# A change to a kernel

A Trainium2 kernel in raw Bass. Each change is traced through the code before it is run; then its result is given, and at the end why.

## The inputs

From the reference program:

~~~python
D_MODEL = 1024
BATCH = 1
SEQ = 512
DEPTH = 2
D_MIX = D_MODEL
ATT_HEADS = 8
ATT_HEAD_DIM = 64
ATT_WIDTH = ATT_HEADS * ATT_HEAD_DIM
MLSTM_HEADS = 4
MLSTM_HEAD_DIM = 128
MLSTM_WIDTH = MLSTM_HEADS * MLSTM_HEAD_DIM
Q_RANK = 256
N_IDX_HEADS = 8
IDX_DIM = 64
INDEX_TOPK = 256
Q_BLOCK = 128
MLSTM_CHUNK = 64
CONV_WIDTH = 4
FFN_HIDDEN = -(-8 * D_MODEL // (3 * 256)) * 256
ROPE_THETA = 10000.0
EPS = 1e-6
IN_SPLITS = (Q_RANK, ATT_WIDTH, ATT_WIDTH, IDX_DIM, N_IDX_HEADS,
             MLSTM_WIDTH, MLSTM_WIDTH, MLSTM_WIDTH, MLSTM_WIDTH, MLSTM_HEADS, MLSTM_HEADS)
IN_COLS = sum(IN_SPLITS)
HEAD_DIM = 64
NSA_HEADS = 8
NSA_KV_HEADS = 2
NSA_GROUP = NSA_HEADS // NSA_KV_HEADS
SB_HEADS = 8
CMP_BLOCK = 32
CMP_STRIDE = 16
SLC_BLOCK = 64
SLC_TOPK = 16
WINDOW = 512
WIN_QBLOCK = 128
SLC_QCHUNK = 64
SB_QBLOCK = 128
D_FF = 2816
CONV_WIDTH_2 = 3
RMS_EPS = 1e-6
NEG_INF = -1e30
FORCE_BONUS = 1e4
NSA_WIDTH = NSA_HEADS * HEAD_DIM
KV_WIDTH = NSA_KV_HEADS * HEAD_DIM
def setup_inputs(seed=0):
    out = dict(first_inputs(seed))
    for name, value in second_inputs(seed + 1).items():
        if name != "x":
            out[name + "_2"] = value
    return out
def setup_inputs(seed=0):
    import zlib
    import numpy as np
    out = dict(_drawn_inputs(seed))
    spreads = {}
    factors = {'conv_b': 8.0,
     'b_igate': 64.0,
     'mlstm_out_norm': 2.816,
     'ck_pe_2': 34.662,
     'ck_b1_2': 64.0,
     'cv_pe_2': 8.0,
     'cv_b1_2': 8.0,
     'g_post_mix_2': 2.807,
     'g_pre_ffn_2': 2.709,
     'conv_b_2': 5.125,
     'g_post_ffn_2': 3.806}
    for name, (base, spread) in spreads.items():
        noise = np.random.default_rng([zlib.crc32(name.encode()), seed]).standard_normal(out[name].shape)
        drawn = base * np.exp(spread * noise) if base else spread * noise
        out[name] = jnp.asarray(drawn.astype(out[name].dtype))
    for name, factor in factors.items():
        out[name] = (out[name] * factor).astype(out[name].dtype)
    return out
~~~

## The kernel

This version passes the check below. Parts that the changes do not touch are left out, as marked.

~~~python
from contextlib import ExitStack, contextmanager
import concourse.bass as bass
import numpy as np
from concourse import mybir
F32 = mybir.dt.float32
F32R = mybir.dt.float32r
I32 = mybir.dt.int32
ALU = mybir.AluOpType
ACT = mybir.ActivationFunctionType
AX_X = mybir.AxisListType.X
P = 128
T = 512
D = 1024
KD = D // P
NT = T // P
LAYERS = 2
STREAM_SEM, FIRST_SEM = 193, 200
# ... lines 18 to 22 left out
HEADS = 8
HD = 64
MH = 4
MD = 128
QR = 256
TOPK = T // 4
NCMP = (T - 32) // 16 + 1
CB = 32
NEG = -1e30
TAKEN = -3e38
# ... lines 33 to 36 left out
C_ID, C_ROT, C_CAUSAL, C_ONES, C_SEL, C_FREQ, C_CMP = 0, 128, 256, 768, 896, 1408, 1409
C_COLS = 1409 + NT * 32
A_PRE, A_POST, A_FPRE, A_FPOST, A_BMOD, A_QN, A_CW, A_CB, A_AN, A_MN, A_BI, A_BF = (
# ... lines 40 to 47 left out
        sems = [ctx.enter_context(nc.semaphore(n, num=FIRST_SEM + k)) for k, n in enumerate(names)]
        with nc.Block() as block:
            yield (block, *sems)
        first = STREAM_SEM if run_ends else FIRST_SEM
# ... lines 52 to 54 left out
        self.nc, self.at, self.end = nc, base, base + size
# ... lines 56 to 61 left out
class Signal:
    def __init__(self, eng, sem):
        self.eng, self.sem, self.n = eng, sem, 0
    def __call__(self, ins):
        self.n += 1
        ins.then_inc(self.sem, 1)
        self.eng.wait_ge(self.sem, self.n)
# ... lines 69 to 72 left out
    def __init__(self, mem, w, base, total, sems, width=lambda t: SLOT):
        self.m, self.w, self.base, self.total, self.width = mem, w, base, total, width
# ... lines 75 to 97 left out
    def heads(self, act, t0, t1):
        for t in range(t0, min(t1, self.total)):
            self.head(act, t // RING, t % RING, self.width(t))
# ... lines 101 to 107 left out
def build(nc, a, out):
# ... lines 109 to 127 left out
    m.col = fixed("col", [P, 32])
# ... lines 129 to 131 left out
    m.sq = fixed("sq", [P, 2, T])
    m.acc = fixed("acc", [P, T])
    m.tmp = fixed("tmp", [P, 2, T])
    ident = m.cst[:, C_ID:C_ID + P]
# ... lines 136 to 138 left out
    ps = [nc.alloc_psum_tensor(f"bank{i}", [P, T], F32) for i in range(8)]
    def causal(tb):
        return m.cst[:, C_CAUSAL + (NT - 1 - tb) * P:C_CAUSAL + T]
# ... lines 142 to 184 left out
    def junction(tag, post=None, pre=None, ahead=None):
        names = ("sum_ready", "root_ready", "x_ready", "square_ready", "square_used", "xsum_ready",
                 "xroot_ready", "scaled_ready", "h_head_ready", "order", "act_order")
        with phase(nc, *names) as (block, sum_ready, root_ready, x_ready, square_ready, square_used,
                                   xsum_ready, xroot_ready, scaled_ready, head_ready, order, act_order):
            A = m.col[:, 0:8]
# ... lines 191 to 318 left out
    def gate_up(tag, s, conv):
# ... lines 320 to 323 left out
        with phase(nc, "gate_base", "up_base", "gate_conv", "gate_act", "hid_ready", "pair_free",
                   "order") as (block, *sems):
# ... lines 326 to 355 left out
            def _(act):
                def body(i, first=False):
                    for j in range(RING):
                        s.head(act, i + j // 2, (j + 2) % RING)
                        pair = j // 2
                        if conv:
# ... lines 362 to 365 left out
                            act.activation(dst[:, pair, :], ps[j][:], ACT.Identity,
                                           bias=m.pc[:, bass.ds(i * 2 + (B_CB + cb + pair), 1)],
                                           scale=m.pc[:, bass.ds(i * 2 + (B_CW + 88 + cb + pair), 1)])\
# ... lines 369 to 382 left out
            def _(dve):
                STEPS = 5 if conv else 2
# ... lines 385 to 387 left out
                        def step(ins):
                            cnt[0] += 1
                            ins.then_inc(order, 1)
                            dve.wait_ge(order, i * (2 * STEPS) + (pair * STEPS + cnt[0]))
# ... lines 392 to 420 left out
    def run(w, base, total, width=lambda t: SLOT):
# ... lines 422 to 477 left out
    def in_products1(s):
# ... lines 479 to 484 left out
        for t, (kind, c) in enumerate(kinds):
# ... lines 486 to 493 left out
        for r, (t, _, _) in enumerate(ropes):
            rope_of.setdefault(t, []).append(r)
        uses = [0] * 8
        before = {}
        for t, (kind, c) in enumerate(kinds):
# ... lines 499 to 509 left out
        with phase(nc, *free_names, "latent_sq", "latent_sum", "latent_root", "latent_ready",
# ... lines 511 to 569 left out
            def _(act):
# ... lines 571 to 574 left out
                for t, (kind, c) in enumerate(kinds):
                    s.heads(act, t + 2, t + 3)
                    act.wait_ge(s.slot_done, t + 1)
                    bank = ps[t % 4]
# ... lines 579 to 596 left out
                    if kind == "conv":
                        act.activation(qk[:, c, :], bank[:], ACT.Identity, bias=m.pc[:, A_CB + c:A_CB + c + 1],
                                       scale=m.pc[:, A_CW + 24 + c:A_CW + 25 + c]).then_inc(conv_base, 1)
# ... lines 600 to 611 left out
            def _(dve):
                step = Signal(dve, order)
                def rope(r):
                    _, bank, dst = ropes[r]
# ... lines 616 to 620 left out
                    dve.wait_ge(bank_free[bank], freed[bank])
                    dve.tensor_tensor(dst, m.tmp[:, 0, :], m.tmp[:, 1, :], ALU.add).then_inc(rope_done, 1)
                    dve.wait_ge(rope_done, r + 1)
                freed = [0] * 8
                for t, (kind, c) in enumerate(kinds):
                    if t == 5:
                        dve.wait_ge(latent_root, 1)
                        dve.reciprocal(m.acc[:], m.acc[:]).then_inc(bank_free[4], 1)
# ... lines 629 to 637 left out
                        dve.sem_inc(latent_ready, 1)
                    for r in rope_of.get(t, ()):
                        rope(r)
                    bank = ps[t % 4]
                    if kind == "conv":
# ... lines 643 to 652 left out
                        dve.sem_inc(bank_free[t % 4], 1)
# ... lines 654 to 679 left out
    def mixer1():
# ... lines 681 to 685 left out
        with phase(nc, *names) as (block, *sems):
            (gate_abs, gate_log, gate_sums, m_exp, rows_turned, cols_ready, peak_row, peak_used, mscore,
             arg_ready, decay, weight_ready, masked, mout, mout_copied, iscore, irelu, irelu_used, sel_ready,
             score, soft_in, weights, turned, turned_copied, pv, out_copied, root_in, root, norm_ready,
             feat_turned, feat_used, order, aorder, porder) = sems
            wi_col = small[:, 0:32]
            bm_col = small[:, 32:64]
            mxs, nmx = small[:, 64:96], small[:, 96:128]
            den, root_c = small[:, 128:160], small[:, 160:192]
# ... lines 695 to 698 left out
            items = [(tb, h) for tb in range(NT) for h in range(HEADS)]
            def attend(pe):
                def scores(i):
                    tb, h = items[i]
                    if i >= 3:
                        pe.wait_ge(soft_in, i - 2)
                    r = slice(64 * (h % 2), 64 * (h % 2) + 64)
                    w_ = (tb + 1) * P
                    pe.matmul(ps[i % 3][:, 0:w_], qT[r, h // 2, tb * P:(tb + 1) * P], kT[r, h // 2, 0:w_],
                              start=True, stop=True).then_inc(score, 1)
                def turn(i):
                    tb, h = items[i]
                    pe.wait_ge(weights, i + 1)
                    if i >= 2:
                        pe.wait_ge(turned_copied, i - 1)
                    for kb in range(tb + 1):
                        ins = pe.transpose(ps[3 + i % 2][:, kb * P:(kb + 1) * P],
                                           pr[:, i % 3, kb * P:(kb + 1) * P], ident)
                    ins.then_inc(turned, 1)
                def values(i):
                    tb, h = items[i]
                    pe.wait_ge(turned_copied, i + 1)
                    if h == 0 and tb >= 2:
                        pe.wait_ge(out_copied, tb - 1)
                    for kb in range(tb + 1):
                        ins = pe.matmul(ps[5 + tb % 2][:, h * HD:(h + 1) * HD], pt[:, i % 2, kb * P:(kb + 1) * P],
                                        va[:, kb, h * HD:(h + 1) * HD], start=(kb == 0), stop=(kb == tb))
                    ins.then_inc(pv, 1)
                N = len(items)
# ... lines 728 to 734 left out
            def square_root(act, g):
                act.wait_ge(root_in, g + 1)
                n_ = MH if g < NT else HEADS
                act.activation(root_c[:, 0:n_], root_c[:, 0:n_], ACT.Sqrt, bias=m.eps[:, 0:1],
                               scale=1.0 / (MD if g < NT else HD)).then_inc(root, 1)
# ... lines 740 to 745 left out
            def mweight(dve, n, wready):
                h, sb = mitems[n]
# ... lines 748 to 754 left out
            def rescale(dve, step, rin, nready, g, src, dst, col, n_, d_, r2):
                bc = lambda c: c.unsqueeze(2).to_broadcast([P, n_, d_])
# ... lines 757 to 763 left out
            def finish(dve, step, ocop, rin, nready, tb):
                dve.wait_ge(pv, HEADS * (tb + 1))
                r_ = small[:, 216:224]
                step(dve.reciprocal(r_, den[:, HEADS * tb:HEADS * (tb + 1)]))
                src = ps[5 + tb % 2][:].rearrange("p (h d) -> p h d", h=HEADS)
                dst = att_n[:, tb, :].rearrange("p (h d) -> p h d", h=HEADS)
                ocop(dve.tensor_tensor(dst, src, r_.unsqueeze(2).to_broadcast([P, HEADS, HD]), ALU.mult))
                sq_ = m.sq[:, 0, :].rearrange("p (h d) -> p h d", h=HEADS)
                step(dve.tensor_tensor(sq_, dst, dst, ALU.mult))
                rin(dve.tensor_reduce(root_c[:, 0:HEADS], sq_, AX_X, ALU.add))
                dve.wait_ge(root, NT + tb + 1)
                step(dve.reciprocal(small[:, 224:232], root_c[:, 0:HEADS]))
                nready(dve.tensor_tensor(dst, dst, small[:, 224:232].unsqueeze(2).to_broadcast([P, HEADS, HD]),
                                         ALU.mult))
            @block.tensor
            def _(pe):
# ... lines 780 to 797 left out
                for h in range(MH):
# ... lines 799 to 802 left out
                    for sb in range(NT):
# ... lines 804 to 806 left out
                        pe.matmul(ps[n % 2][:, 0:T - sb * P], qk[:, 4 + h, sb * P:(sb + 1) * P],
                                  qk[:, h, sb * P:T], start=True, stop=True).then_inc(mscore, 1)
# ... lines 809 to 825 left out
                for g in range(2 * NT):
                    pe.wait_ge(norm_ready, g + 1)
                    if g:
                        pe.wait_ge(feat_used, g)
# ... lines 830 to 832 left out
                    ins.then_inc(feat_turned, 1)
            @block.scalar
            def _(act):
# ... lines 836 to 838 left out
                act.activation(lf_row[:], lf_row[:], ACT.Ln, bias=1.0).then_inc(gate_log, 1)
                act.wait_ge(gate_sums, 1)
                act.activation(f_row[:], f_row[:], ACT.Exp, scale=-1.0).then_inc(m_exp, 1)
# ... lines 842 to 854 left out
                def soften(i):
                    tb, h = items[i]
                    act.wait_ge(soft_in, i + 1)
                    if i >= 3:
                        act.wait_ge(turned, i - 2)
                    w_ = (tb + 1) * P
                    act.activation(pr[:, i % 3, 0:w_], sc[:, i % 2, 0:w_], ACT.Exp, bias=nmx[:, i:i + 1],
                                   scale=HD ** -0.5, accum_out=den[:, i:i + 1]).then_inc(weights, 1)
                def copy_turned(i):
                    tb, h = items[i]
                    act.wait_ge(turned, i + 1)
                    if i >= 2:
                        act.wait_ge(pv, i - 1)
                    w_ = (tb + 1) * P
                    act.activation(pt[:, i % 2, 0:w_], ps[3 + i % 2][:, 0:w_], ACT.Copy).then_inc(turned_copied, 1)
                N = len(items)
# ... lines 871 to 888 left out
            def _(dve):
                step = Signal(dve, order)
                S = lambda sem: Signal(dve, sem)
                sums, cols, args, wready, iused, sready = (S(x) for x in (
                    gate_sums, cols_ready, arg_ready, weight_ready, irelu_used, sel_ready))
                sin_, ocop, rin, nready, fused = (S(x) for x in (soft_in, out_copied, root_in, norm_ready,
# ... lines 895 to 942 left out
                for i, (tb, h) in enumerate(items):
                    w_ = (tb + 1) * P
                    dve.wait_ge(score, i + 1)
# ... lines 946 to 954 left out
                for g in range(2 * NT):
                    tb = g % NT
                    dve.wait_ge(feat_turned, g + 1)
# ... lines 958 to 977 left out
    q2 = mz("q2", [P, 4, T])
# ... lines 979 to 983 left out
    kct, vct = mz("kct", [P, 32]), mz("vct", [P, P])
# ... lines 985 to 994 left out
    def in_products2(s):
# ... lines 996 to 1003 left out
        uses, before = [0] * 8, {}
        for t, (kind, c) in enumerate(kinds):
# ... lines 1006 to 1015 left out
        with phase(nc, *free_names, "unrotated_ready", "rotated_ready", "rope_done", "plain_done",
                   "windows_ready", "hidden_ready", "second_done", "order", "aorder", run_ends=True) as (block, *sems):
            bank_free = sems[0:8]
            (unrotated_ready, rotated_ready, rope_done, plain_done, windows_ready, hidden_ready, second_done,
             order, aorder) = sems[8:]
# ... lines 1021 to 1028 left out
            def _(pe):
# ... lines 1030 to 1034 left out
                for t, (kind, c) in enumerate(kinds):
# ... lines 1036 to 1051 left out
                    elif kind == "compress":
                        kv, q_ = c // 4, c % 4
# ... lines 1054 to 1077 left out
            def _(act):
                for t, (kind, c) in enumerate(kinds):
                    s.heads(act, t + 2, t + 3)
                    act.wait_ge(s.slot_done, t + 1)
                    bank = ps[t % 4]
                    if kind == "rope":
# ... lines 1084 to 1086 left out
                        act.activation(rawb2[:], bank[:], ACT.Copy).then_inc(unrotated_ready, 1)
                    if kind == "plain":
                        act.activation(c, bank[:], ACT.Copy).then_inc(bank_free[t % 4], 1)
                    if kind == "merge":
                        act.activation(gm[:, c, :], bank[:], ACT.Sigmoid).then_inc(bank_free[t % 4], 1)
                    if kind == "compress" and c % 4 == 3:
                        kv = c // 4
                        act.activation(hc[kv], ps[4 + kv][:, 0:32], ACT.Gelu_apprx_tanh,
                                       bias=m.pc[:, B_B1K + kv:B_B1K + kv + 1]).then_inc(hidden_ready, 1)
            @block.vector
            def _(dve):
                step = Signal(dve, order)
                for t, (kind, c) in enumerate(kinds):
                    if kind == "rope":
                        r = rope_of[t]
                        dve.wait_ge(unrotated_ready, r + 1)
                        step(dve.tensor_tensor(m.tmp[:, 0, :], rawb2[:], m.cos[:], ALU.mult))
                        dve.wait_ge(rotated_ready, r + 1)
                        step(dve.tensor_tensor(m.tmp[:, 1, :], ps[t % 4][:], m.sin[:], ALU.mult))
                        dve.sem_inc(bank_free[t % 4], 1)
                        dve.tensor_tensor(c, m.tmp[:, 0, :], m.tmp[:, 1, :], ALU.add).then_inc(rope_done, 1)
                        dve.wait_ge(rope_done, r + 1)
                    if kind in ("value", "svalue") and c == 3:
                        dve.wait_ge(s.slot_done, t + 1)
                        for tb in range(NT):
                            dst = vsw[:, tb, :] if kind == "value" else sv2[:, tb, :]
                            nw = VSW if kind == "value" else T
                            dve.tensor_copy(dst, ps[4 + tb][:, 0:nw]).then_inc(bank_free[4 + tb], 1)
                        dve.wait_ge(bank_free[4 + NT - 1], 1 if kind == "value" else 2)
                    if t == 9:
                        dve.wait_ge(bank_free[1], 2)
                        win = m.tmp[:].rearrange("p a (j n) -> p (a j) n", n=32)
                        for kv, src in enumerate((kc, vc)):
                            pe_col = m.pc[:, B_PEK + CB * kv:B_PEK + CB * (kv + 1)]
                            step(dve.memset(m.tmp[:], 0.0))
                            for half in range(2):
                                j0 = 16 * half
                                view = src[:, j0:j0 + 16 * NCMP].rearrange("p (n j) -> p j n", j=16)
                                step(dve.tensor_tensor(
                                    win[:, j0:j0 + 16, 0:NCMP], view,
                                    pe_col[:, j0:j0 + 16].unsqueeze(2).to_broadcast([P, 16, NCMP]), ALU.add))
                            step(dve.tensor_copy(peh[kv][:], win))
                            step(dve.tensor_tensor(pel[kv][:], win, peh[kv][:].bitcast(F32), ALU.subtract))
                            dve.sem_inc(windows_ready, 1)
                dve.wait_ge(second_done, 1)
# ... lines 1132 to 1196 stand in the diff
                        q_, k_ = sq2[r, h // 2, tb * P:(tb + 1) * P], sk2[r, h // 2, 0:w_]
# ... lines 1198 to 1239 stand in the diff
                    for c in range(4):
                        ins = pe.transpose(ps[g % 2][:, c * P:(c + 1) * P], src[:, c * P:(c + 1) * P], ident)
# ... lines 1242 to 1388 stand in the diff
                    src = ps[g % 2][:].rearrange("p (c t) -> p c t", c=4)
                    c0 = 0 if g < NT else 4
                    ts_ = slice(tb * P, (tb + 1) * P)
                    step(dve.tensor_copy(m.hh[:, c0:c0 + 4, ts_], src))
                    fused(dve.tensor_tensor(m.hl[:, c0:c0 + 4, ts_], src, m.hh[:, c0:c0 + 4, ts_].bitcast(F32),
                                            ALU.subtract))
    def merge2(s):
        with phase(nc, "bank_free", "order", "sum_ready", "head_written") as \
                (block, bank_free, order, sum_ready, head_written):
            @block.sync
            def _(sp):
                s.loads(sp, 0, PROJ + RING)
            @block.gpsimd
            def _(pool):
                s.rests(pool, 0, PROJ + 2)
            @block.tensor
            def _(pe):
                for t in range(PROJ):
                    s.ready(pe, t // RING, t % RING)
                    for half in range(2):
                        n = 2 * t + half
                        if n >= 4:
                            pe.wait_ge(bank_free, n - 3)
                        for k in range(4):
                            wc = slice(k * 256 + half * P, k * 256 + half * P + P)
                            xk = k + 4 * (t // 4)
                            last = three_pass(pe, ps[n % 4][:], m.wh[:, t % 2, wc], m.wl[:, t % 2, wc],
# ... lines 1416 to 1418 left out
            def _(act):
                s.heads(act, 0, PROJ + 2)
                act.wait_ge(s.slot_done, PROJ)
                for k in range(KD):
                    act.wait_ge(sum_ready, k + 1)
                    act.activation(m.hh[:, k, :], m.y[:, k, :], ACT.Copy).then_inc(head_written, 1)
            @block.vector
            def _(dve):
                step = Signal(dve, order)
                for n in range(2 * KD):
                    dve.wait_ge(s.slot_done, n // 2 + 1)
                    dst = m.y[:, n, :] if n < KD else m.tmp[:, 0, :]
                    dve.tensor_tensor(dst, ps[n % 4][:], gm[:, n, :], ALU.mult).then_inc(bank_free, 1)
                    if n >= KD:
                        dve.wait_ge(bank_free, n + 1)
                        dve.tensor_tensor(m.y[:, n - KD, :], m.y[:, n - KD, :], m.tmp[:, 0, :], ALU.add)\
                           .then_inc(sum_ready, 1)
                        dve.wait_ge(sum_ready, n - KD + 1)
                for k in range(KD):
                    dve.wait_ge(head_written, k + 1)
                    dve.tensor_tensor(m.hl[:, k, :], m.y[:, k, :], m.hh[:, k, :].bitcast(F32), ALU.subtract)
    return locals()
def program(nc, a, out):
    env = build(nc, a, out)
    m, junction = env["m"], env["junction"]
    def col(at):
# ... lines 1445 to 1449 left out
    with nc.Fori(0, LAYERS) as l:
        w, at = a["w1"], l * SL1
        env["modulation"](a["wmod"], l * 48, a["pcA"][l])
        ins = run(w, at, IN1)
# ... lines 1454 to 1462 left out
    with nc.Fori(0, LAYERS) as l:
        w, at = a["w2"], l * SL2
        env["params2"](a["pcB"][l])
        ins = run(w, at, IN2)
# ... lines 1467 to 1507 left out
def _constants():
# ... lines 1509 to 1520 left out
    half = np.float32(10000.0) ** (-np.arange(32, dtype=np.float32) / np.float32(32))
    c[:, C_FREQ] = half[np.arange(P) % 32]
    for tb in range(NT):
# ... lines 1524 to 1527 left out
def _layout(i):
# ... lines 1529 to 1533 left out
    for l in range(LAYERS):
# ... lines 1535 to 1550 left out
        for at, v in ((A_PRE, "mix_norm_pre"), (A_POST, "mix_norm_post"), (A_FPRE, "ffn_norm_pre"),
                      (A_FPOST, "ffn_norm_post"), (A_BMOD, "b_mod"), (A_QN, "q_latent_norm"), (A_CW, "conv_w"),
                      (A_CB, "conv_b"), (A_AN, "attn_out_norm"), (A_MN, "mlstm_out_norm")):
# ... lines 1554 to 1559 left out
        heads = [w[:, 64 * h:64 * h + 64] for h in range(HEADS)]
# ... lines 1561 to 1581 left out
        for at, v in ((B_PRE, "g_pre_mix_2"), (B_POST, "g_post_mix_2"), (B_FPRE, "g_pre_ffn_2"),
                      (B_FPOST, "g_post_ffn_2"), (B_CW, "conv_w_2"), (B_CB, "conv_b_2")):
# ... lines 1584 to 1606 left out
~~~

## The check

Each version is built for the chip and then run in the instruction-level simulator with its race detector on. The run must end, and the outputs must be finite and agree with the reference within bounds. A version can fail by a data race, a semaphore race, a deadlock, NaN or inf, wrong values, a read of memory that it has not written, or a refusal by the build. The simulator fills memory that was never written with NaN and refuses most reads of bytes that still belong to an earlier tile. The race detector takes semaphore waits and drains, with what follows from them, as order. Queue order serves between TensorE's matmuls and transposes, except in the row-tile case below; on another engine it does not order a compute instruction's write after an earlier compute instruction's read, whatever the distance. It also counts as data races, when nothing orders them, two engines on one PSUM bank and 32-partition quadrant, reads included; two matmuls from different row tiles of one tiling mode into one bank and quadrant; and two Pool instructions in which different Q7 cores both read or both write the same 16 partitions, the cores being counted from each operand's start partition. A wait on an engine's compute instruction covers its earlier compute instructions. Most reads of SBUF or PSUM bytes last written under another tensor's name are refused, padding included.

## Change 1, to the kernel above

~~~diff
--- before.py
+++ after.py
@@ -1132,65 +1132,71 @@
                 dve.tensor_copy(kct[:, 0:NCMP], ps[6][:, 0:NCMP])
                 dve.tensor_copy(vct[0:NCMP, :], ps[7][0:NCMP, 0:P])
     w3 = Arena(nc, ring_at, RING_BYTES)
-    sc3, pr3, pt3 = w3("sc3", [P, 3, T]), w3("pr3", [P, 3, T]), w3("pt3", [P, 2, T])
-    lg, ng = w3("lg", [P, T]), w3("ng", [P, T])
-    sm3 = w3("sm3", [P, 512])
+    sc3, pr3, pt3 = w3("sc3", [P, 4, T]), w3("pr3", [P, 4, T]), w3("pt3", [P, 2, T])
+    lg, keep = w3("lg", [P, 3, T]), w3("keep", [P, 2, T + 1])
+    sm3 = w3("sm3", [P, 448])
     y3 = Arena(nc, y_at, KD * T * 4)
     o_nsa, o_sb = y3("o_nsa", [P, NT, T]), y3("o_sb", [P, NT, T])
     SCALE = HD ** -0.5
     def mixer2():
-        items = [(kind, tb, h) for tb in range(NT) for h in range(HEADS) for kind in ("slc", "win", "sb")]
-        N, PER_TB = len(items), 3 * HEADS
-        soft_no = {}
-        for i, (kind, tb, h) in enumerate(items):
-            if kind != "sb":
-                soft_no[i] = (0 if kind == "slc" else 32) + HEADS * tb + h
-        sb_no = {i: n for n, i in enumerate(i for i, it in enumerate(items) if it[0] == "sb")}
-        soft_rank = {i: n for n, i in enumerate(i for i, it in enumerate(items) if it[0] != "sb")}
+        items = [(kind, tb, h) for tb in range(NT) for kind in ("slc", "win") for h in (0, 4, 1, 5, 2, 6, 3, 7)]
+        SOFT = len(items)
+        items += [("sb", tb, h) for tb in range(NT) for h in range(HEADS)]
+        N, PAIRS, GROUPS = len(items), len(items) // 2, len(items) // HEADS
+        soft_col = [i // HEADS * HEADS + h for i, (_, _, h) in enumerate(items[:SOFT])]
+        turn_step = [p + (1 if 2 * p < SOFT else 2) for p in range(PAIRS)]
+        turned_at = {s: p for p, s in enumerate(turn_step)}
+        values_at = {s + 1: p for p, s in enumerate(turn_step)}
+        STEPS = turn_step[-1] + 2
         mxs, nmx, den = sm3[:, 0:64], sm3[:, 64:128], sm3[:, 128:192]
         gts = sm3[:, 192:288].rearrange("p (b h c) -> p b h c", b=NT, c=3)
         cneg = sm3[:, 288:288 + 32 * NT].rearrange("p (b n) -> p b n", b=NT)
-        t8 = sm3[:, 416:448]
-        o_bank = {"slc": 5, "win": 6, "sb": 7}
+        t32 = sm3[:, 416:448]
         names = ("gates", "cscore", "cshift", "cexp", "cweights", "cturned", "cturned_copied", "cpv", "cout",
-                 "score", "sfree0", "sfree1", "sfree2", "soft_in", "logs", "neg_ready", "neg_masked", "raw_weights",
-                 "weights_masked", "turned", "turned_copied", "pv", "out_copied", "o_ready", "feat_turned",
-                 "feat_used", "order", "aorder")
+                 "score", "soft_read", "soft_in", "soft_weights", "keeps", "betas", "keeps_masked", "suffixes",
+                 "products", "weights_masked", "turned", "turned_copied", "pv", "out_copied", "o_ready",
+                 "feat_turned", "feat_used", "order")
         with phase(nc, *names) as (block, *sems):
-            (gates, cscore, cshift, cexp, cweights, cturned, cturned_copied, cpv, cout, score, sf0, sf1, sf2,
-             soft_in, logs, neg_ready, neg_masked, raw_weights, weights_masked, turned, turned_copied, pv,
-             out_copied, o_ready, feat_turned, feat_used, order, aorder) = sems
-            sfree = (sf0, sf1, sf2)
-            cs = sc3[:, 0, 0:HEADS * NCMP].rearrange("p (h n) -> p h n", h=HEADS)
-            ptc = pt3[:].rearrange("p a t -> p (a t)")
+            (gates, cscore, cshift, cexp, cweights, cturned, cturned_copied, cpv, cout, score, soft_read,
+             soft_in, soft_weights, keeps, betas, keeps_masked, suffixes, products, weights_masked, turned,
+             turned_copied, pv, out_copied, o_ready, feat_turned, feat_used, order) = sems
+            cs_flat = sc3[:, 0:2, :].rearrange("p a t -> p (a t)")[:, 0:NT * HEADS * NCMP]
+            cs = cs_flat.rearrange("p (b h n) -> p b h n", b=NT, h=HEADS)
+            cs3 = cs_flat.rearrange("p (g n) -> p g n", n=NCMP)
+            ptc = (pt3[:], pr3[:, 0:2, :], pr3[:, 2:4, :], sc3[:, 2:4, :])
+            turn_banks = ((2, 3), (4, 5), (6, 7), (0, 1))
             def heads(h):
                 return slice(64 * (h // 4), 64 * (h // 4) + 64), h % 4
             @block.tensor
             def _(pe):
                 for tb in range(NT):
-                    if tb:
-                        pe.wait_ge(cshift, tb)
+                    for h in (0, 4, 1, 5, 2, 6, 3, 7):
+                        r, b = heads(h)
+                        at = tb * P + b * 32
+                        ins = pe.matmul(ps[h // 4][:, at:at + NCMP], q2[r, b, tb * P:(tb + 1) * P],
+                                        kct[r, 0:NCMP], start=True, stop=True)
+                ins.then_inc(cscore, 1)
+                pe.wait_ge(cweights, 1)
+                for tb in range(NT):
                     for h in range(HEADS):
-                        r, b = heads(h)
-                        ins = pe.matmul(ps[h // 4][:, (h % 4) * 32:(h % 4) * 32 + NCMP], q2[r, b, tb * P:(tb + 1) * P],
-                                        kct[r, 0:NCMP], start=True, stop=True)
-                    ins.then_inc(cscore, 1)
-                    pe.wait_ge(cweights, tb + 1)
+                        ins = pe.transpose(ps[turn_banks[tb][h // 4]][0:NCMP, (h % 4) * P:(h % 4 + 1) * P],
+                                           cs[:, tb, h, :], ident)
+                    ins.then_inc(cturned, 1)
+                for tb in range(NT):
+                    pe.wait_ge(cturned_copied, 2 * tb + 2)
                     for h in range(HEADS):
-                        ins = pe.transpose(ps[2 + h // 4][0:NCMP, (h % 4) * P:(h % 4 + 1) * P], cs[:, h, :], ident)
-                    ins.then_inc(cturned, 1)
-                    pe.wait_ge(cturned_copied, 2 * tb + 2)
-                    if tb:
-                        pe.wait_ge(cout, tb)
-                    for h in range(HEADS):
-                        ins = pe.matmul(ps[5][:, h * HD:(h + 1) * HD], ptc[0:NCMP, h * P:(h + 1) * P],
+                        ins = pe.matmul(ps[turn_banks[tb][0]][:, h * HD:(h + 1) * HD],
+                                        ptc[tb][0:NCMP, h // 4, (h % 4) * P:(h % 4 + 1) * P],
                                         vct[0:NCMP, 64 * (h // 4):64 * (h // 4) + 64], start=True, stop=True)
                     ins.then_inc(cpv, 1)
                 pe.wait_ge(cout, NT)
                 def scores(i):
                     kind, tb, h = items[i]
-                    if i >= 3:
-                        pe.wait_ge(sfree[i % 3], i // 3)
+                    j = i - 4
+                    if 0 <= j < SOFT:
+                        pe.wait_ge(soft_read, j + 1)
+                    elif j >= SOFT:
+                        pe.wait_ge(betas, j - SOFT + 1)
                     w_ = (tb + 1) * P
                     if kind == "sb":
                         r = slice(64 * (h % 2), 64 * (h % 2) + 64)
@@ -1198,42 +1204,45 @@
                     else:
                         r, b = heads(h)
                         q_, k_ = q2[r, b, tb * P:(tb + 1) * P], (ksl if kind == "slc" else kwn)[r, 0:w_]
-                    pe.matmul(ps[i % 3][:, 0:w_], q_, k_, start=True, stop=True).then_inc(score, 1)
+                    pe.matmul(ps[i % 4][:, 0:w_], q_, k_, start=True, stop=True).then_inc(score, 1)
                 def turn(i):
                     kind, tb, h = items[i]
                     if kind == "sb":
-                        pe.wait_ge(weights_masked, sb_no[i] + 1)
+                        pe.wait_ge(weights_masked, i - SOFT + 1)
                     else:
-                        pe.wait_ge(raw_weights, i + 1)
+                        pe.wait_ge(soft_weights, i + 1)
                     if i >= 2:
                         pe.wait_ge(turned_copied, i - 1)
                     for kb in range(tb + 1):
-                        ins = pe.transpose(ps[3 + i % 2][:, kb * P:(kb + 1) * P],
-                                           pr3[:, i % 3, kb * P:(kb + 1) * P], ident)
+                        ins = pe.transpose(ps[4 + i % 2][:, kb * P:(kb + 1) * P],
+                                           pr3[:, i % 4, kb * P:(kb + 1) * P], ident)
                     ins.then_inc(turned, 1)
                 def values(i):
                     kind, tb, h = items[i]
+                    g = i // HEADS
                     pe.wait_ge(turned_copied, i + 1)
-                    if h == 0 and kind == "slc" and tb:
-                        pe.wait_ge(out_copied, 3 * tb)
+                    if i % HEADS == 0 and g >= 2:
+                        pe.wait_ge(out_copied, g - 1)
                     for kb in range(tb + 1):
                         if kind == "sb":
                             v_ = sv2[:, kb, h * HD:(h + 1) * HD]
                         else:
                             v0 = (0 if kind == "slc" else P) + 64 * (h // 4)
                             v_ = vsw[:, kb, v0:v0 + HD]
-                        ins = pe.matmul(ps[o_bank[kind]][:, h * HD:(h + 1) * HD],
+                        ins = pe.matmul(ps[6 + g % 2][:, h * HD:(h + 1) * HD],
                                         pt3[:, i % 2, kb * P:(kb + 1) * P], v_, start=(kb == 0), stop=(kb == tb))
                     ins.then_inc(pv, 1)
-                for i in range(N + 4):
-                    if i < N:
-                        scores(i)
-                    if 0 <= i - 3 < N:
-                        turn(i - 3)
-                    if 0 <= i - 4 < N:
-                        values(i - 4)
+                for s in range(STEPS):
+                    if s < PAIRS:
+                        scores(2 * s)
+                        scores(2 * s + 1)
+                    for one in range(2):
+                        if s in turned_at:
+                            turn(2 * turned_at[s] + one)
+                        if s in values_at:
+                            values(2 * values_at[s] + one)
                 for g in range(2 * NT):
-                    pe.wait_ge(o_ready, g % NT + 1)
+                    pe.wait_ge(o_ready, g + 1)
                     if g >= 2:
                         pe.wait_ge(feat_used, g - 1)
                     src = (o_nsa if g < NT else o_sb)[:, g % NT, :]
@@ -1242,147 +1251,147 @@
                     ins.then_inc(feat_turned, 1)
             @block.scalar
             def _(act):
-                step = Signal(act, aorder)
                 act.activation(sm3[:, 192:288].rearrange("p (b c) -> p b c", b=NT), vsw[:, :, 256:280],
                                ACT.Sigmoid).then_inc(gates, 1)
+                act.wait_ge(cshift, 1)
+                act.activation(cs_flat, cs_flat, ACT.Exp, scale=SCALE).then_inc(cexp, 1)
                 for tb in range(NT):
-                    act.wait_ge(cshift, tb + 1)
-                    act.activation(sc3[:, 0, 0:HEADS * NCMP], sc3[:, 0, 0:HEADS * NCMP], ACT.Exp, scale=SCALE)\
-                       .then_inc(cexp, 1)
                     act.wait_ge(cturned, tb + 1)
-                    if tb:
-                        act.wait_ge(cpv, tb)
                     for half in range(2):
-                        act.activation(ptc[0:NCMP, half * T:(half + 1) * T], ps[2 + half][0:NCMP, :], ACT.Copy)\
+                        act.activation(ptc[tb][0:NCMP, half, :], ps[turn_banks[tb][half]][0:NCMP, :], ACT.Copy)\
                            .then_inc(cturned_copied, 1)
-                def log(i):
-                    kind, tb, h = items[i]
-                    w_ = (tb + 1) * P
+                def exps(i):
+                    n, w_ = soft_col[i], (items[i][1] + 1) * P
+                    if i >= 4:
+                        act.wait_ge(turned, i - 3)
+                    else:
+                        act.wait_ge(cpv, NT)
+                    act.wait_ge(soft_in, i // 2 + 1)
+                    act.activation(pr3[:, i % 4, 0:w_], sc3[:, i % 4, 0:w_], ACT.Exp, bias=nmx[:, n:n + 1],
+                                   scale=SCALE, accum_out=den[:, n:n + 1]).then_inc(soft_weights, 1)
+                def sigmoids(i):
+                    n, w_ = i - SOFT, (items[i][1] + 1) * P
                     act.wait_ge(score, i + 1)
-                    if sb_no[i]:
-                        act.wait_ge(neg_ready, sb_no[i])
-                    step(act.activation(lg[:, 0:w_], ps[i % 3][:, 0:w_], ACT.Abs, scale=SCALE))
-                    step(act.activation(lg[:, 0:w_], lg[:, 0:w_], ACT.Exp, scale=-1.0))
-                    act.activation(lg[:, 0:w_], lg[:, 0:w_], ACT.Ln, bias=1.0).then_inc(logs, 1)
-                def exps(i):
-                    kind, tb, h = items[i]
-                    w_ = (tb + 1) * P
-                    if i >= 3:
-                        act.wait_ge(turned, i - 2)
-                    if kind == "sb":
-                        act.wait_ge(sfree[i % 3], i // 3 + 1)
-                        act.activation(pr3[:, i % 3, 0:w_], sc3[:, i % 3, 0:w_], ACT.Exp).then_inc(raw_weights, 1)
+                    if n >= 3:
+                        act.wait_ge(suffixes, n - 2)
+                    act.activation(lg[:, n % 3, 0:w_], ps[i % 4][:, 0:w_], ACT.Sigmoid, scale=-SCALE)\
+                       .then_inc(keeps, 1)
+                    if n >= 4:
+                        act.wait_ge(products, n - 3)
                     else:
-                        n = soft_no[i]
-                        act.wait_ge(soft_in, soft_rank[i] + 1)
-                        act.activation(pr3[:, i % 3, 0:w_], sc3[:, i % 3, 0:w_], ACT.Exp, bias=nmx[:, n:n + 1],
-                                       scale=SCALE, accum_out=den[:, n:n + 1]).then_inc(raw_weights, 1)
+                        act.wait_ge(soft_weights, i - 3)
+                    act.activation(sc3[:, i % 4, 0:w_], ps[i % 4][:, 0:w_], ACT.Sigmoid, scale=SCALE)\
+                       .then_inc(betas, 1)
                 def copy_turned(i):
                     w_ = (items[i][1] + 1) * P
                     act.wait_ge(turned, i + 1)
                     if i >= 2:
                         act.wait_ge(pv, i - 1)
-                    act.activation(pt3[:, i % 2, 0:w_], ps[3 + i % 2][:, 0:w_], ACT.Copy).then_inc(turned_copied, 1)
-                for i in range(N + 4):
-                    if i < N and items[i][0] == "sb":
-                        log(i)
-                    if 0 <= i - 2 < N:
-                        exps(i - 2)
-                    if 0 <= i - 4 < N:
-                        copy_turned(i - 4)
+                    act.activation(pt3[:, i % 2, 0:w_], ps[4 + i % 2][:, 0:w_], ACT.Copy).then_inc(turned_copied, 1)
+                for s in range(STEPS):
+                    if s < PAIRS:
+                        for one in range(2):
+                            (exps if 2 * s < SOFT else sigmoids)(2 * s + one)
+                    if s in turned_at:
+                        for one in range(2):
+                            copy_turned(2 * turned_at[s] + one)
             @block.gpsimd
             def _(pool):
-                sbs = [i for i, it in enumerate(items) if it[0] == "sb"]
-                def strict(ap):
-                    return pool.affine_select(out=ap, in_=ap, compare_op=ALU.is_gt, fill=0.0, base=0,
+                def strict(ap, fill):
+                    return pool.affine_select(out=ap, in_=ap, compare_op=ALU.is_gt, fill=fill, base=0,
                                               pattern=[[-1, P]], channel_multiplier=1)
-                for n, i in enumerate(sbs):
-                    d = slice(items[i][1] * P, (items[i][1] + 1) * P)
-                    pool.wait_ge(neg_ready, n + 1)
-                    strict(ng[:, d]).then_inc(neg_masked, 1)
-                    pool.wait_ge(raw_weights, i + 1)
-                    strict(pr3[:, i % 3, d]).then_inc(weights_masked, 1)
+                for n in range(N - SOFT + 1):
+                    if n < N - SOFT:
+                        tb = items[SOFT + n][1]
+                        pool.wait_ge(keeps, n + 1)
+                        strict(lg[:, n % 3, tb * P:(tb + 1) * P], 1.0).then_inc(keeps_masked, 1)
+                    if n:
+                        i = SOFT + n - 1
+                        tb = items[i][1]
+                        pool.wait_ge(products, n)
+                        strict(pr3[:, i % 4, tb * P:(tb + 1) * P], 0.0).then_inc(weights_masked, 1)
             @block.vector
             def _(dve):
                 step = Signal(dve, order)
                 S = lambda sem: Signal(dve, sem)
-                shift, cw, co, sin_, neg, ocop, oready, fused = (S(x) for x in (
-                    cshift, cweights, cout, soft_in, neg_ready, out_copied, o_ready, feat_used))
-                free = [S(x) for x in sfree]
-                bc = lambda c, n_: c.unsqueeze(2).to_broadcast([P, HEADS, n_])
+                cw, ocop, fused = (S(x) for x in (cweights, out_copied, feat_used))
                 cm = m.cst[:, C_CMP:C_CMP + 32 * NT].rearrange("p (b n) -> p b n", b=NT)
+                by_group = lambda c: c.unsqueeze(2).to_broadcast([P, NT * HEADS, NCMP])
+                by_block = lambda c: c[:, :, 0:NCMP].unsqueeze(2).to_broadcast([P, NT, 4, NCMP])
                 step(dve.tensor_scalar(cneg, cm, 1.0, -NEG, ALU.subtract, ALU.mult))
+                step(dve.memset(m.sq[:, 1, :], 0.0))
+                step(dve.memset(keep[:, :, T:T + 1], 1.0))
+                dve.wait_ge(cscore, 1)
+                for half in range(2):
+                    zs = ps[half][:].rearrange("p (b h n) -> p b h n", b=NT, h=4)[:, :, :, 0:NCMP]
+                    step(dve.tensor_tensor(cs[:, :, 4 * half:4 * half + 4, :], zs, by_block(cneg), ALU.add))
+                step(dve.tensor_reduce(t32, cs3, AX_X, ALU.max))
+                dve.tensor_tensor(cs3, cs3, by_group(t32), ALU.subtract).then_inc(cshift, 1)
+                dve.wait_ge(cexp, 1)
+                step(dve.tensor_reduce(t32, cs3, AX_X, ALU.add))
+                for half in range(2):
+                    c_ = cs[:, :, 4 * half:4 * half + 4, :]
+                    (cw if half else step)(dve.tensor_tensor(c_, c_, by_block(cm), ALU.mult))
+                step(dve.reciprocal(t32, t32))
+                dve.wait_ge(gates, 1)
+                t_ = t32.rearrange("p (b h) -> p b h", b=NT)
+                step(dve.tensor_tensor(t_, t_, gts[:, :, :, 0], ALU.mult))
+                heads_of = lambda a_: a_.rearrange("p (h d) -> p h d", h=HEADS)
+                by_head = lambda c: c.unsqueeze(2).to_broadcast([P, HEADS, HD])
                 for tb in range(NT):
-                    dve.wait_ge(cscore, tb + 1)
-                    for half in range(2):
-                        zs = ps[half][:, 0:P].rearrange("p (h n) -> p h n", h=4)[:, :, 0:NCMP]
-                        step(dve.tensor_tensor(cs[:, 4 * half:4 * half + 4, :], zs,
-                                               cneg[:, tb, 0:NCMP].unsqueeze(1).to_broadcast([P, 4, NCMP]),
-                                               ALU.add))
-                    step(dve.tensor_reduce(t8[:, 0:8], cs, AX_X, ALU.max))
-                    shift(dve.tensor_tensor(cs, cs, bc(t8[:, 0:8], NCMP), ALU.subtract))
-                    dve.wait_ge(cexp, tb + 1)
-                    step(dve.tensor_reduce(t8[:, 8:16], cs, AX_X, ALU.add))
-                    cw(dve.tensor_tensor(cs, cs, cm[:, tb, 0:NCMP].unsqueeze(1).to_broadcast([P, HEADS, NCMP]),
-                                         ALU.mult))
-                    step(dve.reciprocal(t8[:, 8:16], t8[:, 8:16]))
-                    if tb == 0:
-                        dve.wait_ge(gates, 1)
-                    step(dve.tensor_tensor(t8[:, 8:16], t8[:, 8:16], gts[:, tb, :, 0], ALU.mult))
                     dve.wait_ge(cpv, tb + 1)
-                    co(dve.tensor_tensor(o_nsa[:, tb, :].rearrange("p (h d) -> p h d", h=HEADS),
-                                         ps[5][:].rearrange("p (h d) -> p h d", h=HEADS), bc(t8[:, 8:16], HD),
-                                         ALU.mult))
-                def first(i):
-                    kind, tb, h = items[i]
-                    w_ = (tb + 1) * P
-                    bank = ps[i % 3][:, 0:w_]
+                    dve.tensor_tensor(heads_of(o_nsa[:, tb, :]), heads_of(ps[turn_banks[tb][0]][:]),
+                                      by_head(t_[:, tb, :]), ALU.mult).then_inc(cout, 1)
+                dve.wait_ge(cout, NT)
+                def maxima(p):
+                    for i in (2 * p, 2 * p + 1):
+                        w_ = (items[i][1] + 1) * P
+                        if i >= 4:
+                            dve.wait_ge(soft_weights, i - 3)
+                        dve.wait_ge(score, i + 1)
+                        n = soft_col[i]
+                        dve.tensor_tensor_reduce(sc3[:, i % 4, 0:w_], ps[i % 4][:, 0:w_], causal(items[i][1]),
+                                                 1.0, TAKEN, ALU.add, ALU.max, mxs[:, n:n + 1])\
+                           .then_inc(soft_read, 1)
+                    dve.wait_ge(soft_read, 2 * p + 2)
+                    n = soft_col[2 * p]
+                    dve.tensor_scalar(nmx[:, n:n + 5:4], mxs[:, n:n + 5:4], -SCALE, None, ALU.mult)\
+                       .then_inc(soft_in, 1)
+                def products_of(p):
+                    for i in (2 * p, 2 * p + 1):
+                        n, w_ = i - SOFT, (items[i][1] + 1) * P
+                        dve.wait_ge(keeps_masked, n + 1)
+                        if n >= 2:
+                            dve.wait_ge(products, n - 1)
+                        dve.tensor_tensor_scan(keep[:, n % 2, T - w_:T][:, ::-1], lg[:, n % 3, 0:w_][:, ::-1],
+                                               m.sq[:, 1, 0:w_], 1.0, ALU.mult, ALU.add).then_inc(suffixes, 1)
+                    for i in (2 * p, 2 * p + 1):
+                        n, w_ = i - SOFT, (items[i][1] + 1) * P
+                        dve.wait_ge(suffixes, n + 1)
+                        dve.wait_ge(betas, n + 1)
+                        dve.wait_ge(turned, i - 3)
+                        dve.tensor_tensor(pr3[:, i % 4, 0:w_], sc3[:, i % 4, 0:w_],
+                                          keep[:, n % 2, T - w_ + 1:T + 1], ALU.mult).then_inc(products, 1)
+                def finish(g):
+                    kind, tb, _ = items[g * HEADS]
+                    dve.wait_ge(pv, HEADS * (g + 1))
                     if kind == "sb":
-                        dve.wait_ge(logs, sb_no[i] + 1)
-                        step(dve.tensor_scalar(ng[:, 0:w_], bank, SCALE, 0.0, ALU.mult, ALU.max))
-                        neg(dve.scalar_tensor_tensor(ng[:, 0:w_], ng[:, 0:w_], -1.0, lg[:, 0:w_],
-                                                     ALU.mult, ALU.subtract))
+                        ocop(dve.tensor_copy(o_sb[:, tb, :], ps[6 + g % 2][:]))
                     else:
-                        n = soft_no[i]
-                        if i >= 3:
-                            dve.wait_ge(raw_weights, i - 2)
-                        dve.wait_ge(score, i + 1)
-                        free[i % 3](dve.tensor_tensor_reduce(sc3[:, i % 3, 0:w_], bank, causal(tb), 1.0, TAKEN,
-                                                             ALU.add, ALU.max, mxs[:, n:n + 1]))
-                        sin_(dve.tensor_scalar(nmx[:, n:n + 1], mxs[:, n:n + 1], -SCALE, None, ALU.mult))
-                def second(i):
-                    kind, tb, h = items[i]
-                    w_ = (tb + 1) * P
-                    if kind != "sb":
-                        return
-                    dve.wait_ge(neg_masked, sb_no[i] + 1)
-                    if i >= 3:
-                        dve.wait_ge(raw_weights, i - 2)
-                    one = m.sq[:, 1, 0:w_]
-                    rev = slice(w_ - 1, None, -1)
-                    step(dve.tensor_tensor_scan(sc3[:, i % 3, 0:w_][:, ::-1], one, ng[:, 0:w_][:, ::-1], 0.0,
-                                                ALU.mult, ALU.add))
-                    free[i % 3](dve.scalar_tensor_tensor(sc3[:, i % 3, 0:w_], ps[i % 3][:, 0:w_], SCALE,
-                                                         sc3[:, i % 3, 0:w_], ALU.mult, ALU.add))
-                def finish(tb):
-                    dve.wait_ge(pv, PER_TB * (tb + 1))
-                    v3 = lambda a_: a_.rearrange("p (h d) -> p h d", h=HEADS)
-                    for n, kind in enumerate(("slc", "win")):
-                        col = t8[:, 16:24]
-                        step(dve.reciprocal(col, den[:, 32 * n + 8 * tb:32 * n + 8 * tb + 8]))
-                        step(dve.tensor_tensor(col, col, gts[:, tb, :, n + 1], ALU.mult))
-                        ocop(dve.tensor_tensor(v3(m.tmp[:, 0, :]), v3(ps[o_bank[kind]][:]), bc(col, HD), ALU.mult))
+                        col = t32[:, 0:8]
+                        step(dve.reciprocal(col, den[:, HEADS * g:HEADS * (g + 1)]))
+                        step(dve.tensor_tensor(col, col, gts[:, tb, :, 1 + g % 2], ALU.mult))
+                        ocop(dve.tensor_tensor(heads_of(m.tmp[:, 0, :]), heads_of(ps[6 + g % 2][:]), by_head(col),
+                                               ALU.mult))
                         step(dve.tensor_tensor(o_nsa[:, tb, :], o_nsa[:, tb, :], m.tmp[:, 0, :], ALU.add))
-                    ocop(dve.tensor_copy(o_sb[:, tb, :], ps[7][:]))
-                    dve.sem_inc(o_ready, 1)
-                step(dve.memset(m.sq[:, 1, :], 1.0))
-                for i in range(N + 4):
-                    if i < N:
-                        first(i)
-                    if 0 <= i - 1 < N:
-                        second(i - 1)
-                    if i >= PER_TB and i % PER_TB == 3:
-                        finish(i // PER_TB - 1)
+                    if kind != "slc":
+                        dve.sem_inc(o_ready, 1)
+                finish_at = {min(turn_step[4 * g + 3] + 2, STEPS - 1): g for g in range(GROUPS)}
+                for s in range(STEPS):
+                    if s < PAIRS:
+                        (maxima if 2 * s < SOFT else products_of)(s)
+                    if s in finish_at:
+                        finish(finish_at[s])
                 for g in range(2 * NT):
                     tb = g % NT
                     dve.wait_ge(feat_turned, g + 1)
~~~

### Trace

1. Hunks in order.
- Arena `w3`: `sc3`, `pr3` go to 4 slots, `lg` to 3, `keep` [P,2,513] replaces `ng`, `sm3` shrinks to 448.
- `items`: 64 softmax items (heads 0,4,1,5,...), then 32 "sb" items; pair tables `turn_step`, `turned_at`, `values_at`.
- PE: compressed branch batched over all tb (banks 0/1, then `turn_banks`); scores on `ps[i % 4]`, turns on 4/5, values on `6 + g % 2`.
- ACT: one Exp for `cs_flat`; `exps`, `sigmoids`, `copy_turned`.
- Pool: masks `lg` with 1.0 and `pr3` with 0.0.
- DVE: batched compressed softmax, `maxima`, `products_of`, `finish`.
- Semaphores: 27 names instead of 28.

2. Space. Old: 10·512+512 = 5632 floats, 22528 bytes. New: (4+4+2+3)·512 + 1026 + 448 = 8130 floats, 32520 bytes. `RING_BYTES` and the Arena's rounding are left out, so the total cannot be tested. The cut of `sm3` to 448 matches its use: `t32` ends at 448, `cneg` covers 288 to 416.

3. Compressed scores. `at = tb * P + b * 32`, 31 columns, bank `h // 4`. Heads 0-3 use rows 0:64 into bank 0, heads 4-7 rows 64:128 into bank 1. Do different row tiles meet in one bank? No: the bank follows the row tile. DVE reads `zs` as (b h n), columns 0:31, all written. `cs_flat` is 4·8·31 = 992 of 1024 floats. `by_block` has three free dims with a zero step; the Trainium skill's VectorE operand page names three 3-D patterns for tensor_tensor and its SBUF page keeps the partition apart from the element steps, so three free dims fit.

4. Compressed weights. DVE maxima, subtraction (`cshift`), ACT Exp (`cexp`), DVE sum, mask on two halves, the second signalling `cweights` after `step` waited on the first. PE transposes tb 0..3 into (2,3),(4,5),(6,7),(0,1). Banks 0/1 were read by DVE before `cshift`, hence before `cweights`. Fully masked rows: all values are -1e30, the difference is 0, the sum 31, and the mask makes weights 0; finite.

5. `ptc` aliases: pt3, pr3[0:2], pr3[2:4], sc3[2:4]; `cs` sits in sc3[0:2], so no overlap, and the tensor names agree for write and read. PE waits `cturned_copied >= 2*tb+2` (2,4,6,8), then writes bank 2,4,6,0. DVE reads each after `cpv >= tb+1`; `cout` reaches 4 and PE waits for it before `scores(0)`. K=31 uses one row tile throughout. Later overwrites: `exps(0..3)` wait `cpv >= 4`; `maxima(0)` follows DVE's own `cpv` waits; `copy_turned(0)` waits `turned`, later than `cpv` on PE. Closed.

6. Score banks. `scores(i)` waits `soft_read >= i-3` for i=4..67 and `betas >= i-67` from i=68. At i=68, j=64, `betas >= 1`: ACT issues `keeps` then `betas` on the same bank, and a wait on the later covers the former. Row tiles: even i has h<4, or even h for sb, at rows 0:64; odd i has rows 64:128. Since banks are i%4, each bank keeps one row tile across both parts, including the junction at i=64.

7. Softmax pair p. `maxima(p)` overwrites `sc3[i%4]` after `soft_weights >= i-3` (exps i-4 done). Columns: h=0 and 4 give n and n+4, so `n:n+5:4` names exactly two; the last, 59:64:4, is in range. `soft_read >= 2p+2` precedes the negation, `soft_in` is p+1, and `exps` waits `i//2+1`. `pr3[i%4]` is rewritten only after `turned >= i-3`.

8. Turn and value slots. N=96, 48 pairs, `turn_step` is p+1 up to 32, then 34..49; STEPS = 51. At step s PE runs turn(2p), values(2p-2), turn(2p+1), values(2p-1). `copy_turned(2p)` needs turned 2p+1 and pv 2p-1; the value 2p-2 needs copy 2p-2 from the preceding ACT step. At the gap, step 33 runs only values 62, 63; step 34 runs turn(64), needing copy 62. No cycle.

9. Could the sb part cycle? Middle step s=40, items relative to SOFT n=16,17. DVE scans need `keeps_masked` 17 and 18; Pool reaches n=17 after product 15 (DVE step 39). Products wait `turned >= i-3`: turn of pair 38, which is PE step 40. That turn needs masks for n=12,13; Pool masks n=13 in iteration 14 after `keeps` 15, an ACT step 39 write. ACT step 40 needs suffixes 14 and 15 (scans 13 and 14, DVE steps 38 and 39). PE step 40 scores need betas from ACT step 38. Every edge goes back to an earlier position. First sb step 32: `turned >= 61` is turn(60), PE step 31. The last trip n=31 is masked in Pool iteration 32, which skips the `keeps` wait. Closed.

10. Buffers in sb. `lg[n%3]` is rewritten after `suffixes >= n-2`, so scan n-3 and its Pool mask are done. `sc3[i%4]` waits `products >= n-3`, or for n<4 `soft_weights >= i-3`. `keep[n%2]` waits `products >= n-1`, so product n-2 is done. `pr3` goes DVE, Pool, PE through `products` and `weights_masked`. Pool operands all start at partition 0, so core ownership agrees.

11. Values in sb. `lg` = sigmoid(-z) = 1-beta, with entries j>=row set to 1. The reversed scan computes `lg*state + 0` from 1, with `m.sq[:,1]` zeroed and waited. The product reads `keep[T-w+1:T+1]`, the exclusive suffix; column T holds the memset 1.0 and no scan touches it. Beta times that product, strictly masked, equals the exponential of the old log sums.

12. Finish. Group g needs `pv >= 8(g+1)`; the bank is reused by group g+2 after `out_copied >= g+1`, matching one `ocop` per finish. Finish g=0 is at step 6, PE's first value of group 2 at step 10; g=11 is at min(51,50)=50, the step of its values. den columns 8g..8g+7 match `soft_col`; gate index `1 + g % 2` gives slc then win. `o_ready` counts win groups 1..4, then sb 5..8, matching `g + 1`. The final transposes reuse banks 0/1 after PE's turns of items 92 and 93, whose masks follow betas.

13. The forecast is a pass. The riskiest access is `pr3[:, i % 4]` in `products_of`, closed by `dve.wait_ge(turned, i - 3)`, whose producer does not depend on that product. The remaining doubt is the arena limit, which is not printed.

Verdict before the run: it passes the check (chance of passing: 85 in 100).

### Result

The version passed the check.

## Why change 1 passed

A near version deadlocked:

~~~text
DeadlockException: Deadlock detected!
simulate(): machine quiescent with 7 timeline(s) still parked — deadlock:
  Core 0: DVE waits for PE, PE waits for DVE.
  The program has branches, so an instruction said to be still to come may never run.
  Core 0: DVE is stuck at I-10945 (TensorCopy, kernel.py:1401): feat_turned (Sem224) is 4 and must be >= 5. PE I-9433 (Matmult, kernel.py:1250) adds 1 on each pass of its loop, and PE is stuck in that loop at I-9452; 7 more instructions would add to it.
[cut]
~~~

From that version to this one:

~~~diff
--- before.py
+++ after.py
@@ -1243,5 +1243,5 @@
                             values(2 * values_at[s] + one)
                 for g in range(2 * NT):
-                    pe.wait_ge(o_ready, NT + g + 1 if g >= NT else NT)
+                    pe.wait_ge(o_ready, g + 1)
                     if g >= 2:
                         pe.wait_ge(feat_used, g - 1)
~~~

The tight place is the hand-over to the final transposes. `finish` runs for 12 groups and executes `dve.sem_inc(o_ready, 1)` when `kind != "slc"`: the four "win" groups raise the count to 1..4, the four "sb" groups to 5..8. `pe.wait_ge(o_ready, g + 1)` asks for 1..8. So g = 0..3 read `o_nsa` after the matching "win" group, and g = 4..7 read `o_sb` after the matching "sb" group. The increment is a sequencer operation, but `ocop` or `step` has already waited for the write's own semaphore, so it does not run ahead of the data.

The near version asked for `NT + g + 1 if g >= NT else NT`. Its first four trips wanted 4. The fifth wanted 4 + 4 + 1 = 9, and DVE adds only 8. The message fits: `feat_turned` is 4 and DVE wants 5. It does not name PE's semaphore, but only the `o_ready` wait differs from the version that passed, and DVE was past every `finish`, so the count stood at 8 and that wait could not end. The rule, from the code: a wait may not ask for more than the increments sum to.

Slot reuse holds through counted waits such as `dve.wait_ge(turned, i - 3)` before the `pr3` write.

On a chip. No chip run of this version is shown, and a pass in the simulator leaves that open.

The trace in hindsight. The forecast was right. Step 12 decided the point that the near version broke: "`o_ready` counts win groups 1..4, then sb 5..8, matching `g + 1`". Steps 6 to 10 close slot reuse and cycles, and their counts hold on recounting.

Step 8 is false in "step 33 runs only values 62, 63": with 48 pairs, PE also issues `scores(66)` and `scores(67)` there. That changes no dependency, since those wait for `soft_read` 63 and 64.

Step 2 left the arena limit open because `RING_BYTES` is not printed; its 32520 bytes recount correctly, and the pass settles that the build accepted them. Step 13 named the `pr3` write as riskiest, not the `o_ready` count.

To carry over. When a change splits work into new groups and moves a signal into a branch, total the increments of that semaphore and compare every wait's value, the last trips above all, with that total and with the group that wrote the data read.
